# A change to a kernel

A Trainium2 kernel in Tile. Each change is traced through the code before it is run; then its result is given, and at the end why.

## The inputs

From the reference program:

~~~python
D_MODEL = 1024
BATCH = 1
SEQ = 512
DEPTH = 1
PLE_DIM = 256
EPS = 1e-6
SSD_HEADDIM = 64
SSD_INNER = D_MODEL
SSD_HEADS = SSD_INNER // SSD_HEADDIM
SSD_GROUPS = 2
SSD_STATE = 128
SSD_CONV = 4
SSD_CHUNK = 128
SSD_CONV_CH = SSD_INNER + 2 * SSD_GROUPS * SSD_STATE
CONF_CH = D_MODEL
CONF_KERNEL = 31
OFF_XBC = SSD_INNER
OFF_DT = OFF_XBC + SSD_CONV_CH
OFF_GLU = OFF_DT + SSD_HEADS
OFF_GATE = OFF_GLU + 2 * CONF_CH
N_IN = OFF_GATE + 2 * D_MODEL
N_GROUPS = 4
EXPERTS_PER_GROUP = 8
N_EXPERTS = N_GROUPS * EXPERTS_PER_GROUP
TOP_K = 2
D_EXPERT = 512
MOE_BLOCK = 256
kernel_name = 'hybrid_ssd_conformer_hmoe_block'
~~~

The reference program's inputs, by name, type and shape:

~~~text
x: float32 [1, 512, 1024]
p: float32 [1, 1, 512, 256]
norm_mix_g: float32 [1, 1024]
w_in: float32 [1, 1024, 6672]
ssd_conv_w: float32 [1, 4, 1536]
ssd_conv_b: float32 [1, 1536]
ssd_dt_bias: float32 [1, 16]
ssd_a_log: float32 [1, 16]
ssd_d: float32 [1, 16]
ssd_norm_g: float32 [1, 1024]
w_ssd_out: float32 [1, 1024, 1024]
conf_dw_w: float32 [1, 31, 1024]
conf_dw_b: float32 [1, 1024]
conf_ln_g: float32 [1, 1024]
conf_ln_b: float32 [1, 1024]
w_conf_out: float32 [1, 1024, 1024]
w_o: float32 [1, 1024, 1024]
norm_ffn_g: float32 [1, 1024]
router_group_w: float32 [1, 1024, 4]
router_group_b: float32 [1, 4]
router_expert_w: float32 [1, 1024, 32]
router_expert_b: float32 [1, 32]
expert_w_gate: float32 [1, 32, 1024, 512]
expert_w_up: float32 [1, 32, 1024, 512]
expert_w_down: float32 [1, 32, 512, 1024]
norm_ple_g: float32 [1, 1024]
w_ple_gate: float32 [1, 1024, 1024]
w_ple_proj: float32 [1, 256, 1024]
final_norm_g: float32 [1024]
~~~

## The kernel

This version passes the check below. Parts that the changes do not touch are left out, as marked.

~~~python
from collections import defaultdict
import math
from contextlib import ExitStack
import concourse.bass as bass
import concourse.tile as tile
from concourse import mybir
from concourse._compat import with_exitstack
F32 = mybir.dt.float32
F32R = mybir.dt.float32r
BF = mybir.dt.bfloat16
I32 = mybir.dt.int32
AF = mybir.ActivationFunctionType
# ... lines 13 to 45 left out
GROUPS = []
CAP = []
for _g in PLAN:
    GROUPS.append([])
    for _t in _g.split():
# ... lines 51 to 55 left out
        GROUPS[-1].append(_q)
# ... lines 57 to 69 left out
    0.0, 1.5, 0.5, 1.0, 2.5], lna=[1.0, 2.0, 1.0, 1.5, 2.0, 2.5, 1.5, 2.5], ln2=2.5, lnr=3.0, ln3=[3.5, 3.5,
    4.5, 5.0, 5.5, 5.5, 5.5, 6.0])
_o = 0
for _n, _w in (("slot", 2 * SL), ("desc", PER), ("sel", NEXP), ("rank", 2 * NEXP), ("addv", NEXP),
               ("eid", 1), ("cap", NEXP), ("cap0", NEXP), ("i2", SL)):
    _CST[_n] = (_o, _w)
    _o += _w
NCST = _o
class Parts:
    def __init__(self, tiles, n):
        self.tiles = tiles
        self.n = n
    def __getitem__(self, i):
        t = self.tiles[i[1] // self.n]
        return t[i[0], i[2]] if self.n == 1 else t[i[0], i[1] % self.n, i[2]]
class Timed:
    def __init__(self, eng, clock, cost):
        self.eng = eng
        self.clock = clock
        self.cost = cost
    def __getattr__(self, name):
        f = getattr(self.eng, name)
        def call(*a, **k):
            o = k["out"] if "out" in k else a[0] if a else None
            if o is not None and hasattr(o, "shape"):
                n = 1
                for v in o.shape[1:]:
                    n *= v
                self.clock[0] += self.cost(n, name)
            return f(*a, **k)
        return call
class Core:
    def __init__(self, nc):
        self.nc = nc
        self.pe = [0.0]
        self.dve = [0.0]
        self.vector = Timed(nc.vector, self.dve, lambda n, f: n / 960 + (0.13 if f == "scalar_tensor_tensor" else 0.07))
        self.tensor = Timed(nc.tensor, self.pe, lambda n, f: max(0.107, n / 2350))
    def __getattr__(self, name):
        return getattr(self.nc, name)
@with_exitstack
def tile_hybrid(ctx: ExitStack, tc: tile.TileContext, x, p, chan, rowv, rows, cst, w_in, w_ssd, w_conf, w_o,
                rw, eg, eu, ed, w_pg, w_pp, out, dbg=None):
    nc = Core(tc.nc)
    sb = ctx.enter_context(tc.tile_pool(name="sb", bufs=1))
    ps = ctx.enter_context(tc.tile_pool(name="ps", bufs=1, space=bass.MemoryType.PSUM))
    dr = ctx.enter_context(tc.tile_pool(name="dr", bufs=1, space=bass.MemoryType.DRAM))
    ctx.enter_context(tc.manual_schedule())
    def st(shape, dt, tag, bufs=1):
        return sb.tile(shape, dt, name=tag, tag=tag, bufs=bufs)
    def acc():
        return ps.tile([128, 512], F32, name="acc", tag="acc", bufs=6)
    def acc2():
        return ps.tile([128, 512], F32, name="acc2", tag="acc2", bufs=2)
    def mm(o, a, b, start, stop):
        nc.tensor.matmul(o, a, b, start=start, stop=stop)
        if b.dtype == F32:
            nc.pe[0] += max(0.1, 3 * o.shape[-1] / 2370)
    chv = st([128, NCHAN], F32, "chan")
    nc.gpsimd.dma_start(chv, chan)
    def ch(n, i, w=1):
        o = _CH[n][0]
        return chv[:, o + i:o + i + w]
    rwv = st([128, rowv.shape[1]], F32, "rowv")
    nc.gpsimd.dma_start(rwv, rowv.to_broadcast([128, rowv.shape[1]]))
    ident = st([128, 128], F32, "ident")
    nc.gpsimd.memset(ident, 0.0)
    nc.gpsimd.affine_select(out=ident, in_=ident, compare_op=OP.not_equal, fill=1.0, base=0,
                            pattern=[[-1, 128]], channel_multiplier=1)
    tri = st([128, 128], F32, "tri")
    nc.gpsimd.memset(tri, 1.0)
    nc.gpsimd.affine_select(out=tri, in_=tri, compare_op=OP.is_ge, fill=0.0, base=0,
                            pattern=[[1, 128]], channel_multiplier=-1)
    ones = st([128, 128], F32, "ones")
    nc.gpsimd.memset(ones, 1.0)
    identr = st([128, 128], F32R, "identr")
    nc.vector.tensor_copy(identr, ident)
    negm = st([128, 128], F32, "k2", 4)
    nc.gpsimd.memset(negm, 0.0)
    nc.gpsimd.affine_select(out=negm, in_=negm, compare_op=OP.is_ge, fill=-1e30, base=0,
# ... lines 150 to 155 stand in the diff
        x = st([128, w], F32, "rsx", 2)
        nc.vector.tensor_scalar(x, ss, 1.0 / n, EPS, op0=OP.mult, op1=OP.add)
        return x
    def rstd_of(x, w):
        i = st([128, w], I32, "rsi")
        nc.vector.tensor_scalar(i, x.bitcast(I32), 1, None, op0=OP.logical_shift_right)
        nc.vector.tensor_scalar(i, i, -1.0, 1597463007.0, op0=OP.mult, op1=OP.add)
        nc.vector.tensor_scalar(x, x, -0.5, None, op0=OP.mult)
        r = st([128, w], F32, "rst", 3)
        y = i.bitcast(F32)
        t = st([128, w], F32, "rsx", 2)
        for _ in range(3):
            if w == 1:
                nc.vector.scalar_tensor_tensor(t, y, x, y, op0=OP.mult, op1=OP.mult)
            else:
                nc.vector.tensor_mul(t, y, y)
                nc.vector.tensor_mul(t, t, x)
            nc.vector.scalar_tensor_tensor(r, t, 1.5, y, op0=OP.add, op1=OP.mult)
            y = r
        return r
    def split_t(dsth, dstl, src, g):
        if g is not None:
            nc.scalar.activation(dsth, src, AF.Copy, scale=g)
            nc.vector.scalar_tensor_tensor(dstl, src, g, dsth, op0=OP.mult, op1=OP.subtract)
        else:
            nc.scalar.copy(dsth, src)
            nc.vector.tensor_sub(dstl, src, dsth)
    pend = {}
    def page(shape, dt, key):
        v = pend.pop(key, None)
        if v is None:
            v = st([128, 4 * T], dt, "w", PAGES)
            pend[key] = v[:, 2 * T:]
            v = v[:, :2 * T]
        return v.rearrange("p (a b) -> p a b", b=shape[2]) if len(shape) == 3 else v
    def pages(n, dt):
        k = object()
        return Parts([page([128, 2, T], dt, k) for _ in range(n)], 2)
    al = slice(None)
    LAG = TUNE["lag"]
    LEAD = TUNE["lead"]
    units = []
    loads = []
    jobs = defaultdict(list)
    state = {"pairs": 0, "n": 0, "load": 0, "room": 4, "split": 0, "lo": 0, "credit": 0, "top": 0}
    def load(src, wide):
        loads.append(dict(src=src, wide=wide))
        return loads[-1]
    def unit(src, mms, cost=0.0, plain=False):
        srcs = [] if src is None else src if isinstance(src, list) else [src]
        units.append(dict(lds=[load(s, plain) for s in srcs], mms=mms, cost=cost, plain=plain))
        return len(units) - 1
    def job(n, f, *a):
        jobs[n].append((f, a))
    tasks = []
    def task(early, late, cost, f, *a):
        tasks.append((early, late, cost, f, a))
    def pump():
        while state["load"] < len(loads):
            ld = loads[state["load"]]
            if state["room"] <= (1 if ld["wide"] else 0):
                return
            src = ld["src"]()
            if ld["wide"]:
                state["room"] -= 2
                ld["t"] = st([128] + list(src.shape[1:]), F32, "w", PAGES)
            else:
                state["room"] -= 1
                ld["t"] = page([128] + list(src.shape[1:]), F32, "raw")
            nc.sync.dma_start(ld["t"], src)
            state["load"] += 1
    def free(n):
        state["room"] += n
    def split_hi():
        n = state["split"]
        if n >= len(units):
            return False
        u = units[n]
        if u["lds"] and not u["plain"]:
            ld = u["lds"][0]
# ... lines 236 to 241 left out
            u["wh"], u["wl"] = [page(list(u["raw"].shape), F32R, n) for _ in range(2)]
# ... lines 243 to 245 left out
    def split_lo():
# ... lines 247 to 250 left out
        u = units[n]
# ... lines 252 to 264 left out
    def fill_pe(n, room):
        while room > 0:
            t = min((t for t in tasks if t[0] <= n), key=lambda t: t[1], default=None)
            if t is None:
# ... lines 269 to 273 left out
    def after(u):
# ... lines 275 to 279 left out
        while True:
            t = min((t for t in tasks if t[0] <= n), key=lambda t: t[1], default=None)
            if t is None or (state["credit"] <= 0 and t[1] > n):
# ... lines 283 to 286 left out
    def step():
# ... lines 288 to 296 left out
        u = units[n]
# ... lines 298 to 301 left out
        elif u["mms"] is not None:
            u["mms"](u["wh"], u["wl"])
        after(u)
    def run(upto=None):
        while state["n"] < (len(units) if upto is None else upto):
            step()
# ... lines 308 to 321 left out
    def tokproj(key, w, ah, alo, n, done=None, pre=None):
        first = None
        for kb in range(4):
            def mms(wh, wl, kb=kb):
                if kb == 0:
                    P[key, n] = [acc() for _ in range(NT)]
                for c in range(NT):
# ... lines 329 to 335 left out
                    if kb == 3 and done is not None:
                        done(c)
            if kb == 3 and pre is not None:
                pre()
            i = unit(block(w, kb * 256, 256, n * 512, 512), mms)
            first = i if first is None else first
        return first
    xl, xn = [Parts([page([128, D], F32, "x") for _ in range(NT)], 1) for _ in range(2)]
# ... lines 344 to 366 left out
    cj = [None] * KD
# ... lines 368 to 391 left out
    live = [0]
# ... lines 393 to 434 left out
    def xbc(j):
# ... lines 436 to 453 left out
        def trans():
            if not xs:
                xs.extend(pages(2, F32) for _ in range(2))
# ... lines 457 to 476 left out
        pt = [None, None]
# ... lines 478 to 510 left out
        pt = acc()
# ... lines 512 to 520 left out
    def dt1():
# ... lines 522 to 525 left out
        nc.vector.tensor_add(raw, p2[:, :64].rearrange("p (c n) -> p c n", n=16), rwv[:, None, 0:16].to_broadcast(W))
# ... lines 527 to 532 left out
    def dt2():
# ... lines 534 to 551 left out
        nc.vector.scalar_tensor_tensor(dta, dt, -1.0, S["ea"][:, None, :].to_broadcast(W), op0=OP.mult, op1=OP.mult)
# ... lines 553 to 595 left out
    C = [dict() for _ in range(NT)]
# ... lines 597 to 604 left out
    def ssd_decay(c, q):
        cs = slice(c * 128, (c + 1) * 128)
        pg = acc()
        mm(pg, identr, negr[:, None, :].to_broadcast([128, 4, 128]), True, False)
        for i in range(4):
            hh = 4 * q + i
            mm(pg[:, i * 128:(i + 1) * 128], S["sl"][:, hh:hh + 1].to_broadcast([48, 128]), S["hm"][:, cs],
# ... lines 612 to 617 left out
    def ssd_mix(c, q):
        m = C[c]["m", q]
        g = q // 2
        nc.vector.tensor_tensor(m, m, C[c]["cb"][:, g:g + 1, :].to_broadcast([128, 4, 128]), op=OP.mult)
# ... lines 622 to 628 left out
    def ssd_skip(c):
        y = st([128, D], F32, "k4", 2)
        for g in range(2):
            gs = slice(g * 512, (g + 1) * 512)
            nc.vector.tensor_tensor(r3(y[:, gs]), r3(xs[g][al, c, al]),
                                    rwv[:, 32 + 8 * g:40 + 8 * g, None].to_broadcast(B8), op=OP.mult)
# ... lines 635 to 656 left out
    def ssd_carry(c, g):
# ... lines 658 to 662 left out
        else:
            nw = prev[g]
            nc.vector.tensor_tensor(r3(nw), r3(nw), S["cd"][:, c, g * 8:(g + 1) * 8, None].to_broadcast(B8), op=OP.mult)
# ... lines 666 to 681 left out
        pt = acc()
# ... lines 683 to 744 left out
    at = {}
    n = 0
    for w in seq:
        at[w] = n
# ... lines 749 to 784 left out
    def ln2():
# ... lines 786 to 788 left out
        nc.vector.tensor_tensor(t, ident[:, None, :].to_broadcast(w), r[:, :, None].to_broadcast(w), op=OP.mult)
# ... lines 790 to 823 left out
        pt = []
# ... lines 825 to 861 left out
    def p_tr(k):
        pt = acc()
        for c in range(NT):
            nc.tensor.transpose(pt[:, c * 128:(c + 1) * 128], pj["p"][:, c, k * 128:(k + 1) * 128], ident)
        if k == 0:
            pj["h"], pj["l"] = [page([128, 2, T], F32R, "ph") for _ in range(2)]
# ... lines 868 to 879 left out
    NO = len(units)
# ... lines 881 to 883 left out
    NB = len(units)
# ... lines 885 to 890 left out
    def rout_load():
        gf = st([128, D], F32, "bt")
        nc.gpsimd.dma_start(gf, rows[0:1, :].to_broadcast([128, D]))
# ... lines 894 to 896 left out
    def rout_scale():
        rws = R["rws"]
        nc.vector.tensor_tensor(rws, rws, ch("ffng", 0, KD)[:, :, None].to_broadcast([128, KD, 36]), op=OP.mult)
# ... lines 900 to 907 left out
        pt = acc()
# ... lines 909 to 952 left out
    def small(shape):
        n = 1
        for v in shape[1:]:
            n *= v
        b = next(b for b in banks if b[1] + n <= 512)
        v = b[0][:shape[0], b[1]:b[1] + n]
        b[1] += n
        if len(shape) == 3:
            v = v.rearrange("p (a b) -> p a b", b=shape[2])
        elif len(shape) == 4:
            v = v.rearrange("p (a b c) -> p a b c", b=shape[2], c=shape[3])
# ... lines 964 to 988 left out
    GW = {gi: QS * len(g) for gi, g in enumerate(GROUPS)}
# ... lines 990 to 994 left out
    def gu_unit(gi, q, i, kp):
        quad = GROUPS[gi][q]
        def mms(ws):
            if kp == 0:
                PG[gi, q, i] = acc()
            for kk in range(4):
                k = 4 * kp + kk
                strips(PG[gi, q, i], XT[gi, k // 2][:, k % 2, q * QS:(q + 1) * QS], [w[:, kk, :] for w in ws], quad,
                       k == 0, k == KD - 1)
        return unit([lambda b=m[0]: weights((eg, eu)[i], b)[:, 4 * kp:4 * kp + 4, :] for m in quad], mms, BT["mm"],
                    True)
    def d_unit(gi, q, fp):
        quad = GROUPS[gi][q]
# ... lines 1008 to 1025 left out
        pt = acc()
# ... lines 1027 to 1030 left out
        HT[gi, q] = t
    def one_hot(gi):
        if gi == 0:
            G["ohs"] = st([128, 2, NT, 2 * QS], F32R, "w", PAGES)
        return G["ohs"][:, gi % 2]
    def hot(gi, q):
        if q == 0:
            G["oh", gi] = one_hot(gi)
        for b, j0, ns in GROUPS[gi][q]:
            r = ns * ST
            o = q * QS + j0 * ST
            nc.vector.tensor_tensor(G["oh", gi][:, :, o:o + r], cs_("slot")[:, None, :r].to_broadcast([128, NT, r]),
                                    R["pos"][:, :, b:b + 1].to_broadcast([128, NT, r]), op=OP.is_equal)
    def hot_first(c):
        if c == 0:
            G["oh", 0] = one_hot(0)
        w = [128, 4, 2 * ST]
        nc.vector.tensor_tensor(G["oh", 0][:, c].rearrange("p (j s) -> p j s", s=2 * ST),
                                cs_("slot")[:, None, :2 * ST].to_broadcast(w),
                                R["pos"][:, c, :4, None].to_broadcast(w), op=OP.is_equal)
    def disp_mm(gi, kp, pt, a):
        w = GW[gi]
        for kk in range(2):
            k = 2 * kp + kk
            for c in range(NT):
                mm(pt[:, kk * w:(kk + 1) * w], R[("u2h", "u2l")[a]][:, c, k * 128:(k + 1) * 128],
                   G["oh", gi][:, c, :w], a == 0 and kk == 0 and c == 0, a == 1 and kk == 1 and c == NT - 1)
    def disp_out(gi, kp, pt):
        w = GW[gi]
        t = st([128, 2, w], F32, "cj", 9)
        nc.scalar.copy(t, pt[:, :2 * w].rearrange("p (k s) -> p k s", k=2))
        XT[gi, kp] = t
    def disp(gi, kp):
        pt = acc()
        for a in range(2):
            disp_mm(gi, kp, pt, a)
        disp_out(gi, kp, pt)
    def back(gi, q):
        oh = G["oh", gi]
        po = acc()
        for c in range(NT):
            mm(po[:, c * 128:(c + 1) * 128], oh[:, c, q * QS:(q + 1) * QS], identr, True, True)
        t = st([128, T], F32R, "glu", 3)
        nc.scalar.copy(t, po)
        G["oht", gi, q] = t
        pg = acc()
        for c in range(NT):
            for a in range(2):
                mm(pg[:, :NEXP], oh[:, c, q * QS:(q + 1) * QS], R["gat"][:, c, a], c == 0 and a == 0,
                   c == NT - 1 and a == 1)
        gt = st([128, 1], F32, "gt", 4)
        for b, j0, ns in GROUPS[gi][q]:
            for j in range(j0, j0 + ns):
                js = slice(j * ST, (j + 1) * ST)
                nc.vector.tensor_copy(gt[js], pg[js, b:b + 1])
        G["gt", gi, q] = gt
    def y_hi(gi, q, n):
        if n == 0:
            G["y", gi, q] = [st([128, D], F32R, t, b) for t, b in ((("ct", 1), ("btok", 1)), (("k4", 2), ("bt", 1)))[q]]
        ns = slice(n * 512, (n + 1) * 512)
        nc.scalar.activation(G["y", gi, q][0][:, ns], PY[gi, q][n], AF.Copy, scale=G["gt", gi, q])
    def y_lo(gi, q, n):
        a, b = G["y", gi, q]
        ns = slice(n * 512, (n + 1) * 512)
        nc.vector.scalar_tensor_tensor(b[:, ns], PY[gi, q][n], G["gt", gi, q], a[:, ns], op0=OP.mult, op1=OP.subtract)
    def combine(gi, c, n):
        po = acc()
        nq = len(GROUPS[gi])
        for q in range(nq):
            for a in range(2):
                mm(po, G["oht", gi, q][:, c * 128:(c + 1) * 128], G["y", gi, q][a][:, n * 512:(n + 1) * 512],
                   q == 0 and a == 0, q == nq - 1 and a == 1)
        hv = hh_["h"][:, c, n * 512:(n + 1) * 512]
        nc.vector.tensor_add(hv, hv, po)
    def p_unit(n):
        def mms(wh, wl):
            for c in range(NT):
                p_mm(c, wh, wl)
                p_out(n, c)
        return unit(lambda: w_pp.rearrange("(k p) n -> p k n", p=128)[:, :, n * 512:(n + 1) * 512], mms, 5.5)
# ... lines 1111 to 1122 stand in the diff
            for k in range(2):
                job(first - 3 + k, p_tr, k)
            job(first - 2, free, 2)
            job(first - 2, free, -8)
        for q in range(len(g)):
            for kp in range(2):
                for i in range(2):
                    u = gu_unit(gi, q, i, kp)
            job(u - 1, hid_act, gi, q)
            job(u, hid_mul, gi, q)
            job(u, fill_now, BT["fill"][0])
            job(u, hid_tr, gi, q)
            job(u, fill_now, BT["fill"][1])
            if last:
                job(u - 1, free, -2)
            for f in range(2):
                u = d_unit(gi, q, f)
            task(combined, u - 1, 1.4, back, gi, q)
            if last:
                job(u - 1, free, -2)
            for n in range(2):
                job(u, y_hi, gi, q, n)
                job(u, y_lo, gi, q, n)
        if last:
            for n in range(2):
                for c in range(NT):
                    job(u, combine, gi, c, n)
# ... lines 1150 to 1162 stand in the diff
    E = {}
    def e_sq(c, n):
        hv = hh_["h"][:, c, n * 512:(n + 1) * 512]
        j = st([128, 512], BF, "k2", 4)
        nc.scalar.activation(j, hv, AF.Square, accum_out=E["ss"][:, c, n:n + 1])
    def e_rstd(cs):
        t = st([128, len(cs)], F32, "dt")
        nc.vector.scalar_tensor_tensor(t, E["ss"][:, cs[0]:cs[-1] + 1, 1], 1.0 / D, E["x"][:, cs[0]:cs[-1] + 1],
                                       op0=OP.mult, op1=OP.add)
        return rstd_of(t, len(cs))
    def e_ms():
        E["x"] = st([128, NT], F32, "dtA")
        nc.vector.tensor_scalar(E["x"], E["ss"][:, :, 0], 1.0 / D, EPS, op0=OP.mult, op1=OP.add)
    def e_all():
        e_ms()
        E["r"] = st([128, NT], F32, "et")
        nc.vector.tensor_scalar(E["r"], e_rstd(range(NT)), 0.5, None, op0=OP.mult)
    def e_tr(k):
        if k == 0:
            E["h"] = st([128, KD, T], F32R, "uh")
            E["l"] = st([128, KD, T], F32R, "ul")
        pt = acc()
        for c in range(NT):
            nc.tensor.transpose(pt[:, c * 128:(c + 1) * 128], hh_["h"][:, c, k * 128:(k + 1) * 128], ident)
        split_t(E["h"][:, k, :], E["l"][:, k, :], pt, ch("pleg", k))
    def e_mm(o, c, k, wh, wl):
        cs = slice(c * 128, (c + 1) * 128)
        mm(o, E["h"][:, k, cs], wh, k == 0, False)
        mm(o, E["h"][:, k, cs], wl, False, False)
        mm(o, E["l"][:, k, cs], wh, False, k == KD - 1)
    def e_gate(c, n, pt, cols=slice(0, 512)):
        sg = st([128, T], F32, "k2", 4)[:, cols]
        nc.scalar.activation(sg, pt, AF.Tanh, scale=E["r"][:, c:c + 1])
        nc.vector.scalar_tensor_tensor(sg, sg, 1.0, pj["o", n, c // 2][:, c % 2, cols], op0=OP.add, op1=OP.mult)
        hv = hh_["h"][:, c, n * 512 + cols.start:n * 512 + cols.stop]
        nc.vector.tensor_add(hv, hv, sg)
    def e_gain(c):
        E["o", c] = page([128, D], F32, "eo")
        ns = slice(0, 512)
        nc.gpsimd.tensor_mul(E["o", c][:, ns], hh_["h"][:, c, ns], E["gf"][:, ns])
    def e_out(c, r):
        o = E["o", c]
        for n in range(2):
            ns = slice(n * 512, (n + 1) * 512)
            if n == 0:
                nc.scalar.activation(o[:, ns], o[:, ns], AF.Copy, scale=r)
            else:
                nc.vector.scalar_tensor_tensor(o[:, ns], hh_["h"][:, c, ns], r, E["gf"][:, ns], op0=OP.mult,
                                               op1=OP.mult)
            if c == NT - 1:
                nc.sync.dma_start(out[c * 128:(c + 1) * 128, ns], o[:, ns])
        if c < NT - 1:
            nc.sync.dma_start(out[c * 128:(c + 1) * 128, :], o)
    def e_unit(n, kb):
        def first(wh, wl):
            if kb == 0:
                P["pg", 0] = [acc() for _ in range(NT)]
            for c in range(NT):
                for kk in range(2):
                    e_mm(P["pg", 0][c], c, 2 * kb + kk, wh[:, kk, :], wl[:, kk, :])
        def second(wh, wl):
            E["w", kb] = wh, wl
            if kb < 3:
                return
            def prod(c, cols):
                pt = acc()[:, cols]
                for k in range(KD):
                    wh, wl = E["w", k // 2]
                    e_mm(pt, c, k, wh[:, k % 2, cols], wl[:, k % 2, cols])
                return pt
            al_ = slice(0, 512)
            for c in (0, 1):
                e_gate(c, 1, prod(c, al_))
                e_sq(c, 1)
            pt = prod(2, al_)
            r = e_rstd([0, 1])
            e_out(0, r[:, 0:1])
            e_gate(2, 1, pt)
            e_sq(2, 1)
            e_out(1, r[:, 1:2])
            hs = [(cols, prod(3, cols)) for cols in (slice(0, 256), slice(256, 512))]
            e_gate(3, 1, hs[0][1], hs[0][0])
            r2 = e_rstd([2])
            e_gate(3, 1, hs[1][1], hs[1][0])
            e_sq(3, 1)
            e_out(2, r2)
            e_out(3, e_rstd([3]))
        return unit(lambda: w_pg.rearrange("(k p) n -> p k n", p=128)[:, 2 * kb:2 * kb + 2, n * 512:(n + 1) * 512], first if n == 0 else second)
    NE = len(units)
    for n in range(2):
        for kb in range(4):
            e_unit(n, kb)
    for c in range(NT):
        job(NE + 4, lambda c=c: e_gate(c, 0, P["pg", 0][c]))
        job(NE + 5, e_gain, c)
        job(NE + 5, e_sq, c, 0)
    job(NE + 5, e_ms)
    pump()
    first_norm()
    split()
    split()
    state["top"] = len(units) - 1
    run(NB)
    h = hh_["h"]
# ... lines 1267 to 1272 stand in the diff
        return
    W4 = [128, NT, NGRP]
    W8 = [128, NT, PER]
    W48 = [128, NT, NGRP, PER]
    R["u2h"] = st([128, NT, D], F32R, "uh")
    R["u2l"] = st([128, NT, D], F32R, "ul")
    nc.vector.scalar_tensor_tensor(R["x"], R["ss"][:, :, 1], 1.0 / D, R["x"], op0=OP.mult, op1=OP.add)
    rs = rstd_of(R["x"], NT)
    def half(t, c, n):
        return t[:, c].rearrange("t (k p) -> t k p", k=KD)[:, :, n * 64:(n + 1) * 64]
    for n in range(2):
        for c in range(NT):
            nc.scalar.activation(half(R["u2h"], c, n), R["g", c, n].rearrange("t (k p) -> t k p", k=KD), AF.Copy,
                                 scale=rs[:, c:c + 1])
    def u2_lo(n, c):
        t = R.pop(("g", c, n)).rearrange("t (k p) -> t k p", k=KD)
        nc.vector.scalar_tensor_tensor(half(R["u2l"], c, n), t, rs[:, c:c + 1], half(R["u2h"], c, n),
                                       op0=OP.mult, op1=OP.subtract)
    lg = small([128, NT, 36])
    nc.vector.tensor_tensor(lg, R["pl"][:, :NT * 36].rearrange("p (c n) -> p c n", n=36),
                            rs[:, :, None].to_broadcast([128, NT, 36]), op=OP.mult)
    nc.vector.tensor_tensor(lg, lg, rwv[:, None, 48:84].to_broadcast([128, NT, 36]), op=OP.add)
    desc = cs_("desc")[:, None, :]
    def argmax1(v, n):
        w = [128, NT, n]
        mx_ = small([128, NT, 1])
        nc.vector.tensor_reduce(mx_, v, axis=AX.X, op=OP.max)
        e = small(w)
        nc.vector.tensor_tensor(e, v, mx_.to_broadcast(w), op=OP.is_equal)
        nc.vector.tensor_tensor(e, e, desc[:, :, PER - n:].to_broadcast(w), op=OP.mult)
        m2 = small([128, NT, 1])
        nc.vector.tensor_reduce(m2, e, axis=AX.X, op=OP.max)
        nc.vector.tensor_tensor(e, e, m2.to_broadcast(w), op=OP.is_equal)
        return mx_, e
    gl = lg[:, :, 0:NGRP]
    gm, gs = argmax1(gl, NGRP)
    ge = small(W4)
    nc.vector.tensor_sub(ge, gl, gm.to_broadcast(W4))
    nc.scalar.activation(ge, ge, AF.Exp)
    gsb = gs[:, :, :, None].to_broadcast(W48)
    t48 = small(W48)
    nc.vector.tensor_tensor(t48, lg[:, :, NGRP:].rearrange("p c (g i) -> p c g i", i=PER), gsb, op=OP.mult)
    ein = small(W8)
    nc.vector.tensor_reduce(ein, t48.rearrange("p c g i -> p c i g"), axis=AX.X, op=OP.add)
    m1v, s1h = argmax1(ein, PER)
    ein2 = small(W8)
    nc.vector.scalar_tensor_tensor(ein2, s1h, -1e38, ein, op0=OP.mult, op1=OP.add)
    m2v, s2h = argmax1(ein2, PER)
    ex = small([128, NT, 1])
    nc.vector.tensor_sub(ex, m2v, m1v)
    nc.scalar.activation(ex, ex, AF.Exp)
    a8 = small(W8)
    nc.vector.tensor_add(a8, s1h, s2h)
    asg = st([128, NT, NEXP], BF, "dtx", 4)
    nc.vector.tensor_tensor(asg.rearrange("p c (g i) -> p c g i", i=PER), a8[:, :, None, :].to_broadcast(W48), gsb,
                            op=OP.mult)
    pp = acc()
    for c in range(NT):
        o = pp[:, c * NEXP:(c + 1) * NEXP]
        mm(o, CS["tri"], asg[:, c, :], True, c == 0)
        for b in range(c):
            mm(o, CS["ones"], asg[:, b, :], False, b == c - 1)
    pw = st([128, NT, 2 * NEXP], F32, "cb", 2)
    posr = pw[:, :, :NEXP]
    nc.vector.tensor_mul(posr, pp[:, :NT * NEXP].rearrange("p (c e) -> p c e", e=NEXP), asg)
    R["pos"] = posr
    for c in range(NT):
        hot_first(c)
    for i in range(2 * NT):
        u2_lo(i // NT, i % NT)
    N2 = 2 * NEXP
    def order0():
        pc = acc()
        for c in range(NT):
            mm(pc[:, :NEXP], CS["ones"], asg[:, c, :], c == 0, c == NT - 1)
        R["pc"] = pc
    def order1():
        val = small([128, NEXP])
        nc.vector.scalar_tensor_tensor(val, R["pc"][:, :NEXP], float(NEXP), cs_("addv"), op0=OP.mult, op1=OP.add)
        vs = small([N2, NEXP])
        nc.vector.tensor_mul(vs, val[:N2], cs_("sel")[:N2])
        col = small([N2, 1])
        nc.vector.tensor_reduce(col, vs, axis=AX.X, op=OP.add)
        nc.vector.tensor_scalar(vs, val[:N2], col, None, op0=OP.is_gt)
        key = small([N2, 1])
        nc.vector.tensor_reduce(key, vs, axis=AX.X, op=OP.add)
        perm = small([N2, N2])
        nc.vector.tensor_scalar(perm, cs_("rank")[:N2], key, None, op0=OP.is_equal)
        R.update(col=col, perm=perm)
    def order2():
        pe_ = acc()
        mm(pe_[:, :NEXP], cs_("eid")[:NEXP].to_broadcast([NEXP, 128]), R["perm"][:NEXP, :NEXP], True, True)
        mm(pe_[:, NEXP:2 * NEXP], R["col"][:NEXP].to_broadcast([NEXP, 128]), R["perm"][:NEXP, :NEXP], True, True)
        R["pe"] = pe_
    def order3():
        eidf = small([128, NEXP])
        nc.vector.tensor_copy(eidf, R["pe"][:, :NEXP])
        eid = st([1, NEXP], I32, "wd")
        nc.vector.tensor_copy(eid, eidf[0:1])
        over = small([128, NEXP])
        nc.vector.tensor_sub(over, R["pe"][:, NEXP:2 * NEXP], cs_("cap"))
        R.update(eid=eid, eidf=eidf, over=over)
    def order4():
        gp = small([128, NT, 1])
        nc.vector.tensor_reduce(gp, ge, axis=AX.X, op=OP.add)
        nc.vector.reciprocal(gp, gp)
        den = small([128, NT, 1])
        nc.vector.tensor_scalar(den, ex, 1.0, None, op0=OP.add)
        nc.vector.reciprocal(den, den)
        w1 = small([128, NT, 1])
        nc.vector.tensor_mul(w1, den, gp)
        w2 = small([128, NT, 1])
        nc.vector.tensor_mul(w2, w1, ex)
        g8 = small(W8)
        nc.vector.tensor_tensor(g8, s1h, w1.to_broadcast(W8), op=OP.mult)
        nc.vector.tensor_tensor(ein2, s2h, w2.to_broadcast(W8), op=OP.mult)
        nc.vector.tensor_add(g8, g8, ein2)
        nc.vector.tensor_tensor(pw[:, :, NEXP:].rearrange("p c (g i) -> p c g i", i=PER),
                                g8[:, :, None, :].to_broadcast(W48), gsb, op=OP.mult)
    def order5():
        pt = acc()
        for c in range(NT):
            nc.tensor.transpose(pt[:N2, c * 128:(c + 1) * 128], pw[:, c, :], ident)
        pwt = st([N2, T], F32, "k2", 4)
        nc.scalar.copy(pwt, pt[:N2])
        R["pwt"] = pwt
    def order6():
        po = acc()
        for c in range(NT):
            mm(po[:, c * N2:(c + 1) * N2], R["pwt"][:, c * 128:(c + 1) * 128], R["perm"], True, True)
        R["po"] = po
    def order7():
        pov = R["po"][:, :NT * N2].rearrange("p (c n) -> p c n", n=N2)
        pos = small([128, NT, NEXP])
        nc.vector.tensor_copy(pos, pov[:, :, :NEXP])
        R["pos"] = pos
        gat = st([128, NT, 2, NEXP], F32R, "cb", 2)
        nc.vector.tensor_copy(gat[:, :, 0], pov[:, :, NEXP:])
        nc.vector.tensor_sub(gat[:, :, 1], pov[:, :, NEXP:], gat[:, :, 0])
        R["gat"] = gat
    def order8():
        ext = small([128, NEXP])
        nc.vector.tensor_scalar(ext, R["over"], 0.0, None, op0=OP.is_gt)
        for i in range(1, T // SL):
            nc.vector.scalar_tensor_tensor(ext, R["over"], 32.0 * SL * i, ext, op0=OP.is_gt, op1=OP.add)
        tot = small([128, 1])
        nc.vector.tensor_reduce(tot, ext, axis=AX.X, op=OP.add)
        ntot = st([1, 1], I32, "cd")
        nc.vector.tensor_copy(ntot, tot[0:1])
        icnt = small([128, 1])
        nc.vector.memset(icnt, 0.0)
        R.update(ext=ext, ntot=ntot, icnt=icnt)
    state["top"] = NE
    for i, f in enumerate((order0, order4, order1, order2, order3, order5, order6, order7, order8)):
        job(NB + (i + 1) // 2, f)
    pts = [acc() for _ in range(4)]
    for a in range(2):
        for k in range(4):
            disp_mm(0, k, pts[k], a)
    for k in range(4):
        disp_out(0, k, pts[k])
# ... lines 1434 to 1440 stand in the diff
    with tc.For_i(0, n_ext):
        bank = [st([128, 512], F32, "k2", 4), 0]
        banks.append(bank)
        cum = ext
        for sft in (1, 2, 4, 8, 16):
            nx_ = small(W32)
            nc.vector.tensor_copy(nx_[:, :sft], cum[:, :sft])
            nc.vector.tensor_add(nx_[:, sft:], cum[:, sft:], cum[:, :NEXP - sft])
            cum = nx_
        cpr = small(W32)
        nc.vector.tensor_sub(cpr, cum, ext)
        sel = small(W32)
        nc.vector.tensor_scalar(sel, cpr, icnt, None, op0=OP.is_le)
        sl2 = small(W32)
        nc.vector.tensor_scalar(sl2, cum, icnt, None, op0=OP.is_gt)
        nc.vector.tensor_mul(sel, sel, sl2)
        nc.vector.tensor_mul(sl2, sel, eidf)
        ef = small([128, 1])
        nc.vector.tensor_reduce(ef, sl2, axis=AX.X, op=OP.add)
        ei_t = st([1, 1], I32, "ea")
        nc.vector.tensor_copy(ei_t, ef[0:1])
        ereg = nc.sync.value_load(ei_t, min_val=0, max_val=NEXP - 1)
        base = small([128, 1])
        nc.vector.tensor_mul(sl2, sel, cpr)
        nc.vector.tensor_reduce(base, sl2, axis=AX.X, op=OP.add)
        nc.vector.tensor_sub(base, icnt, base)
        nc.vector.tensor_mul(sl2, sel, cs_("cap0"))
        nc.vector.tensor_reduce(ef, sl2, axis=AX.X, op=OP.add)
        nc.vector.scalar_tensor_tensor(base, base, float(SL), ef, op0=OP.mult, op1=OP.add)
        t4 = st([128, NT, NEXP], F32, "k2", 4)
        pcol = small([128, NT])
        nc.vector.tensor_tensor(t4, pos, sel[:, None, :].to_broadcast([128, NT, NEXP]), op=OP.mult)
        nc.vector.tensor_reduce(pcol, t4, axis=AX.X, op=OP.add)
        nc.vector.tensor_scalar(pcol, pcol, base, None, op0=OP.subtract)
        gcol = st([128, NT, 2], F32R, "nac")
        gc1 = small([128, NT])
        for a in range(2):
            nc.vector.tensor_tensor(t4, gat[:, :, a], sel[:, None, :].to_broadcast([128, NT, NEXP]), op=OP.mult)
            nc.vector.tensor_reduce(gc1, t4, axis=AX.X, op=OP.add)
            nc.vector.tensor_copy(gcol[:, :, a], gc1)
        oh = st([128, NT, SL], F32R, "m", 2)
        for c in range(NT):
            nc.vector.tensor_scalar(oh[:, c, :], cs_("slot")[:, :SL], pcol[:, c:c + 1], None, op0=OP.is_equal)
        xt = st([128, KD, 2, 2, SL // 2], F32R, "k4", 2)
        for k in range(KD):
            pt = acc()
            for a, u in enumerate((R["u2h"], R["u2l"])):
                for c in range(NT):
                    mm(pt[:, a * SL:(a + 1) * SL], u[:, c, k * 128:(k + 1) * 128], oh[:, c, :], c == 0, c == NT - 1)
            x_ = xt[:, k]
            nc.scalar.copy(x_.rearrange("p h a s -> p a h s"),
                           pt[:, :2 * SL].rearrange("p (a h s) -> p a h s", a=2, s=SL // 2))
        po = acc()
        for c in range(NT):
            mm(po[:SL, c * 128:(c + 1) * 128], oh[:, c, :], identr, True, True)
        oht = st([SL, T], F32R, "glu", 3)
        nc.scalar.copy(oht, po[:SL])
        pg = acc()
        for c in range(NT):
            mm(pg[:SL, :2], oh[:, c, :], gcol[:, c, :], c == 0, c == NT - 1)
        gt = st([SL, 1], F32, "gt", 4)
        nc.vector.tensor_copy(gt, pg[:SL, 0:1])
        nc.vector.tensor_add(gt, gt, pg[:SL, 1:2])
        def piece(w, shape, r0):
            t = st(shape, F32, "k4", 2)
            v = w[bass.ds(ereg, 1)].rearrange("o a n -> (o a) n")
            v = v.rearrange("(k p) n -> p k n", p=128) if w is ed else v.rearrange("(p k) n -> p k n", p=128)
            nc.sync.dma_start(t, v[:, r0:r0 + shape[1], :])
            v = t.rearrange("p k n -> p (k n)")
            r = []
            for i in range(2):
                a = st([128, 512], F32R, "cj", 9)
                nc.scalar.copy(a, v[:, i * 512:(i + 1) * 512])
                b = st([128, 512], F32R, "cj", 9)
                nc.vector.tensor_sub(b, v[:, i * 512:(i + 1) * 512], a)
                r.append((a, b))
            return r
        gu = []
        for w in (eg, eu):
            o = acc()
            for q in range(4):
                for kk, (wh, wl) in enumerate(piece(w, [128, 2, DE], 2 * q)):
                    k = 2 * q + kk
                    a = xt[:, k].rearrange("p h a s -> p (h a s)")
                    mm(o, a, wh, k == 0, False)
                    mm(o, a, wl, False, k == KD - 1)
            t = st([128, DE], F32, "k2", 4)
            nc.scalar.copy(t, o)
            gu.append(t)
        pt = acc()
        for i, v in enumerate(gu):
            for f in range(4):
                mm(pt[:, i * 256 + f * 64:i * 256 + (f + 1) * 64], v[:, f * 128:(f + 1) * 128], cs_("i2"), True, True)
        hd = st([128, 4, SL], F32, "k2", 4)
        nc.scalar.activation(hd, pt[:, :256].rearrange("p (f s) -> p f s", s=SL), AF.Silu)
        nc.vector.tensor_mul(hd, hd, pt[:, 256:].rearrange("p (f s) -> p f s", s=SL))
        hs = st([128, 4, 128], F32R, "m", 2)
        nc.scalar.copy(hs[:, :, :SL], hd)
        nc.vector.tensor_sub(hs[:, :, SL:], hd, hs[:, :, :SL])
        py = [acc2(), acc2()]
        for f in range(4):
            for n, (wh, wl) in enumerate(piece(ed, [128, 1, D], f)):
                mm(py[n], hs[:, f, :], wh, f == 0, False)
                mm(py[n], hs[:, f, :], wl, False, f == 3)
        tb = st([SL, D], F32, "bt")
        s2 = st([SL, D], F32, "k4", 2)
        for n in range(2):
            ns = slice(n * 512, (n + 1) * 512)
            nc.scalar.copy(tb[:, ns], py[n][SL:])
            nc.vector.tensor_add(s2[:, ns], py[n][:SL], tb[:, ns])
        ya = st([SL, D], F32R, "ct")
        nc.scalar.activation(ya, s2, AF.Copy, scale=gt)
        yb = st([SL, D], F32R, "btok")
        nc.vector.scalar_tensor_tensor(yb, s2, gt, ya, op0=OP.mult, op1=OP.subtract)
        for c in range(NT):
            for n in range(2):
                po = acc()
                for i, y in enumerate((ya, yb)):
                    mm(po, oht[:, c * 128:(c + 1) * 128], y[:, n * 512:(n + 1) * 512], i == 0, i == 1)
                hv = h[:, c, n * 512:(n + 1) * 512]
# ... lines 1561 to 1566 stand in the diff
        return
    E["ss"] = st([128, NT, 2], F32, "ss", 2)
    E["gf"] = st([128, D], F32, "bt")
    nc.gpsimd.dma_start(E["gf"], rows[1:2, :].to_broadcast([128, D]))
    for k in range(4):
        e_tr(k)
        if k < 3:
            split()
    for k in range(4, KD):
        job(NE + k // 2 - 2, e_tr, k)
    for c in range(NT):
        for n in range(2):
            job(NE + 1 + c // 2, e_sq, c, n)
    job(NE + 3, e_all)
    state["top"] = len(units) - 1
    run()
_INS = ["x", "p", "chan", "rowv", "rows", "cst", "w_in", "w_ssd_out", "w_conf_out", "w_o", "rw", "eg", "eu", "ed",
        "w_ple_gate", "w_ple_proj"]
def layout(i):
    import numpy as np
    def cols(v, w):
        v = np.asarray(v)
        return v.reshape(-1, 128, *v.shape[1:]).swapaxes(0, 1).reshape(128, w)
    a = {}
    a["x"] = np.asarray(i["x"])[0]
    a["p"] = np.asarray(i["p"])[0, 0]
    parts = [("mix", i["norm_mix_g"][0]), ("c4w", np.asarray(i["ssd_conv_w"])[0].T), ("c4b", i["ssd_conv_b"][0]),
             ("ssdg", i["ssd_norm_g"][0]), ("dww", np.asarray(i["conf_dw_w"])[0].T), ("dwb", i["conf_dw_b"][0]),
             ("lng", i["conf_ln_g"][0]), ("lnb", i["conf_ln_b"][0]), ("pleg", i["norm_ple_g"][0]),
             ("ffng", i["norm_ffn_g"][0])]
    a["chan"] = np.concatenate([cols(v, _CH[n][1]) for n, v in parts], axis=1)
    a["rowv"] = np.concatenate([np.asarray(i[n])[0] for n in ("ssd_dt_bias", "ssd_a_log", "ssd_d", "router_group_b",
                                                             "router_expert_b")])[None]
    a["rows"] = np.stack([np.asarray(i["norm_ffn_g"])[0], np.asarray(i["final_norm_g"])])
    e32 = np.arange(NEXP)
    p64 = np.arange(2 * NEXP)
    c = np.zeros((128, NCST), a["x"].dtype)
    def put(n, v):
        o, w = _CST[n]
        c[:len(v), o:o + w] = v
    put("slot", np.tile(np.arange(1, 2 * SL + 1), (128, 1)))
    put("desc", np.tile(np.arange(PER, 0, -1), (128, 1)))
    put("sel", p64[:, None] % NEXP == e32[None])
    put("rank", np.where(p64[:, None] // NEXP == p64[None] // NEXP, np.array(RANK)[p64 % NEXP][None], -1))
    put("addv", np.tile(31 - e32 + np.where(e32 < NFIX, (NFIX - e32) * 65536, 0), (128, 1)))
    put("cap", np.tile([32 * (c + 1) - 0.5 + (65536 * (NFIX - b) if b < NFIX else 0) for b, c in enumerate(CAP)],
                       (128, 1)))
    put("cap0", np.tile(CAP, (128, 1)))
    r = np.arange(128)[:, None]
    put("i2", 32 * (r // 64) + r % 32 == np.arange(SL)[None])
    put("eid", p64[:, None] % NEXP)
    a["cst"] = c
    a["rw"] = np.concatenate([np.asarray(i["router_group_w"])[0], np.asarray(i["router_expert_w"])[0]], axis=1)
    for n, s in (("w_in", "w_in"), ("w_ssd_out",) * 2, ("w_conf_out",) * 2, ("w_o",) * 2, ("eg", "expert_w_gate"),
                 ("eu", "expert_w_up"), ("ed", "expert_w_down"), ("w_ple_gate",) * 2, ("w_ple_proj",) * 2):
        a[n] = np.asarray(i[s])[0]
    return {n: np.ascontiguousarray(a[n]) for n in _INS}
def kernel(**inputs):
    import concourse.bacc as bacc
    from concourse.bass_utils import run_bass_kernel_spmd
    arrays = layout(inputs)
    nc = bacc.Bacc("TRN2", target_bir_lowering=False, num_devices=1)
    args = [nc.dram_tensor(n, arrays[n].shape, mybir.dt.from_np(arrays[n].dtype), kind="ExternalInput").ap()
            for n in _INS]
    args.append(nc.dram_tensor("out", (T, D), F32, kind="ExternalOutput").ap())
    with tile.TileContext(nc) as tc:
        tile_hybrid(tc, *args)
    r = run_bass_kernel_spmd(nc, [arrays], core_ids=[0])
    return r.results[0]["out"].reshape(1, T, D)
~~~

## The check

Each version is built for the chip and then run in the instruction-level simulator with its race detector on. The run must end, and the outputs must be finite and agree with the reference within bounds. A version can fail by a data race, a semaphore race, a deadlock, NaN or inf, wrong values, a read of memory that it has not written, or a refusal by the build. The simulator fills memory that was never written with NaN and refuses most reads of bytes that still belong to an earlier tile. Tile gives a tile its slot at its first write; tiles of one tag take their slots in the order in which the code first writes them, while other ready work may be reordered; a deadlock over slots is found when the kernel is built. The race detector takes semaphore waits and drains, with what follows from them, as order. Queue order serves between TensorE's matmuls and transposes, except in the row-tile case below; on another engine it does not order a compute instruction's write after an earlier compute instruction's read, whatever the distance. It also counts as data races, when nothing orders them, two engines on one PSUM bank and 32-partition quadrant, reads included; two matmuls from different row tiles of one tiling mode into one bank and quadrant; and two Pool instructions in which different Q7 cores both read or both write the same 16 partitions, the cores being counted from each operand's start partition. A wait on an engine's compute instruction covers its earlier compute instructions. Most reads of SBUF or PSUM bytes last written under another tensor's name are refused, padding included.

## Change 1, to the kernel above

~~~diff
--- before.py
+++ after.py
@@ -150,6 +150,11 @@
                             pattern=[[1, 128]], channel_multiplier=-1)
     negr = st([128, 128], F32R, "negr")
     nc.vector.tensor_copy(negr, negm)
+    def warm(n, pt=None):
+        pt = acc() if pt is None else pt
+        for _ in range(n):
+            nc.tensor.matmul(pt, identr, identr[:, None, :].to_broadcast([128, pt.shape[1] // 128, 128]), start=True,
+                             stop=True)
     def junk():
         return st([128, D], BF, "k2", 4)
     def mean_sq(ss, n, w):
@@ -1111,12 +1116,14 @@
     def fill_now(room):
         fill_pe(state["n"], room)
     combined = NB + 4
+    NL = None
     for gi, g in enumerate(GROUPS):
         last = gi == len(GROUPS) - 1
         first = len(units)
         if last:
             for n in range(2):
                 p_unit(n)
+            NL = len(units)
             job(first - 6, free, -2)
             job(first - 5, p_load)
             job(first - 5, free, -2)
@@ -1150,13 +1157,14 @@
             continue
         for n in range(2):
             for c in range(NT):
-                task(u + 1, u + 5, 0.23 * 2 * len(g), combine, gi, c, n)
+                task(u + 1, u + (5 if gi < len(GROUPS) - 2 else 2), 0.23 * 2 * len(g), combine, gi, c, n)
         combined = u + 5
         o = first + (BT["late"][0] if gi == 0 else BT["late"][1])
         for q in range(len(GROUPS[gi + 1])):
             job(o, hot, gi + 1, q)
         for kp in range(4):
-            task(o + 1, u, 0.115 * 16, disp, gi + 1, kp)
+            if gi < len(GROUPS) - 2:
+                task(o + 1, u, 0.115 * 16, disp, gi + 1, kp)
     for i in range(3):
         unit(None, None)
     NC = len(units)
@@ -1267,6 +1275,7 @@
     rout_tr(NT - 1, 1)
     for c in (2, 3):
         rout_mm(c, 1)
+    warm(21)
     if dbg == "h1":
         for c in range(NT):
             nc.sync.dma_start(out[c * 128:(c + 1) * 128, :], h[:, c, :])
@@ -1434,7 +1443,7 @@
         if k % 2:
             step()
             step()
-    run(NC)
+    run(NL)
     W32 = [128, NEXP]
     ext, ntot, icnt, eidf, pos, gat = (R[n] for n in ("ext", "ntot", "icnt", "eidf", "pos", "gat"))
     n_ext = nc.values_load(ntot, min_val=0, max_val=T * 2 // SL + NEXP)
@@ -1561,6 +1570,9 @@
                 nc.vector.tensor_add(hv, hv, po)
         nc.vector.tensor_scalar(icnt, icnt, 1.0, None, op0=OP.add)
     banks.remove(bank)
+    for kp in range(4):
+        disp(len(GROUPS) - 1, kp)
+    run(NC)
     if dbg == "moe":
         for c in range(NT):
             nc.sync.dma_start(out[c * 128:(c + 1) * 128, :], h[:, c, :])
~~~

### Trace

1. The diff, hunk by hunk.
 - `warm(n, pt)` is defined: matmuls of `identr` by `identr` into an "acc" bank.
 - `NL = len(units)` is recorded after the two `p_unit` calls of the last group.
 - Combine tasks of the last-but-one group get late `u + 2` instead of `u + 5`. Their `disp` tasks for the last group are dropped.
 - `warm(21)` is placed after the last `rout_mm`.
 - `run(NC)` before the overflow loop becomes `run(NL)`.
 - After `banks.remove(bank)` come four `disp(len(GROUPS) - 1, kp)` calls and `run(NC)`. Tags shared across the moved loop include "ct", "btok", "k4", "bt", "glu", "gt", "cj", "k2", "m", "acc" and "acc2".

2. Operands of `warm`. `pt` is [128, 512], so `pt.shape[1] // 128` = 4 and the moving operand is [128, 4, 128], 512 columns: one 2 KiB bank. `ssd_decay` issues the same form, `mm(pg, identr, negr[:, None, :].to_broadcast([128, 4, 128]), True, False)`, into a [128, 512] bank. Both inputs are F32R. `identr` is written by `nc.vector.tensor_copy(identr, ident)`, and `back` still reads it later, so its bytes are live. Legal.

3. Can the 21 writes race or corrupt another sum? All carry `start=True` and land in one full bank held by their own tile. The Trainium skill's PSUM page says `first_mm` clears bits over that bank only, on the quadrants written; another tile has another bank. Among themselves they are TensorE instructions at one full-array position, where MATMULs complete in program order. Nobody reads the tile, so NaN cannot come from it.

4. Can the extra "acc" tile block the ring of six? It is released after its own matmuls, which need nothing later. Afterwards come `pp = acc()`, then the four `pts`. `R["pl"]` is read by the `lg` line, emitted before `pp`. `pp` is read by `posr`, before `pts`. Whichever tile a slot must wait for, its reader is emitted earlier. No cycle shows in the printed lines.

5. Which units are run before the loop now? Let u be the last `d_unit` index of the last-but-one group. The two `p_unit` calls are u+1 and u+2, so NL = u+3. `run(NL)` steps while `state["n"] < u + 3`, thus up to u+2. The last group's `gu_unit` entries begin at u+3, after the loop.

6. Are combines of the last-but-one group finished before the loop overwrites their operands? The loop writes `ya` into "ct", `yb` into "btok", `tb` into "bt", `xt` into "k4" and `oht` into "glu". A combine left behind would read the old `G["y", ...]` after a successor in a one-slot tag: a deadlock. Tasks have early u+1, late u+2. `after` breaks only for `state["credit"] <= 0 and t[1] > n`; at n = u+2 the late value u+2 is not greater, so every one is drained even without credit. Their y inputs come from `job(u, y_hi, ...)` and `y_lo`, a unit earlier. With the old u+5 some could have been left; the new number closes it. The lines defining n in `after` are left out, but `state["n"]` before or after increment gives u+2 or u+3, both sufficient.

7. Other pending tasks at NL. `back` of the last group has early `combined` = u+5, so it cannot run before the loop; its "glu" and "gt" tiles come afterwards. `disp` tasks for the last group no longer exist, so none is doubled. Earlier groups' `disp` has late at their own u. Nothing is stranded.

8. Is `G["oh", last]` there for the moved `disp`? `hot` is a job at `o = first + BT["late"][1]`, with `first` that of the last-but-one group. The removed task ran from o+1 with late u, so o is meant to lie inside the group; the value of `BT` is left out. `G["ohs"]` is in tag "w", which the loop never allocates. Half `gi % 2` is not rewritten by a later group. `R["u2h"]` and `R["u2l"]`, tags "uh" and "ul", are replaced only in `e_tr`, after `run(NC)`.

9. Reads of `disp` and its output. For each kp, 2 × 2 × 4 = 16 matmuls go to one bank, start on a=0, kk=0, c=0; the kk=1 half finds bits cleared by that start and overwrites, as the PSUM page describes. `disp_out` then writes one "cj" tile; four fill `XT[last, 0..3]`. Loop pieces in "cj" (9 slots) are all consumed by loop matmuls, so the slots come free. `gu_unit` follows in `run(NC)`, after the writes.

10. Does the loop have its own inputs at NL? `order8` is job NB + 9 // 2 = NB+4, before the last groups, and it sets `ext`, `ntot`, `icnt`; `order7` sets `pos` and `gat`. `gat`, tag "cb", is read in the loop and again by `back` after it; no loop line allocates "cb". `eid` for later weight loads is in "wd", also untouched.

11. Prefetched weights across the loop. `pump` may have issued last-group loads into "w" pages before it. Each is gated by `room`, raised only by already emitted work, so none needs a release from after the loop. The loop's "k4" pieces are separate slots. Could the in-flight loads be lost at the back edge? Semaphores are Tile's to generate, and consumers after the loop still depend on those writes.

12. After the loop: last-group y tiles take "ct" and "btok" after the loop's readers; `E["gf"]` in "bt" is written after `run(NC)`. Values: `h` receives the loop's sums before the last group's instead of after. Both are in-place adds on `hv`, so only rounding order changes. With zero trips the same slots are simply free.

13. Weighing. The riskiest new access is the loop's reuse of "ct", "btok" and "glu" while the last-but-one group's combines still need them; it is closed by late `u + 2` against NL = u+3. The second is the moved `disp` with its one-hot in "w", closed by the absence of that tag in the loop. Residual doubt rests on left-out lines of `after`, `BT` and the hidden-layer tags. The forecast is a pass.

Verdict before the run: it passes the check (chance of passing: 80 in 100).

### Result

The version passed the check. It also gave the right result on a Trainium2 chip.

## Why change 1 passed

A near version deadlocked:

~~~text
DeadlockException: Deadlock detected!
Tile cj_7702 (needed by I-7541, BassTileLoopBlock from kernel.py::1448) is waiting for a slot of tag 'cj' (without tag= or offset=, a tile's tag is its name) of pool 'sb' (bufs=9); only 4 of that tag's slots are held (by cj_7057, cj_7083, cj_7213, cj_7232), but this control-flow block can't start until as many are free as its body uses.
If the tiles on a line above must be live at the same time, raise bufs= for their tag or give some of them another tag.
  line 1640, in kernel: with tile.TileContext(nc) as tc:
~~~

From that version to this one:

~~~diff
--- before.py
+++ after.py
@@ -151,8 +151,9 @@
     negr = st([128, 128], F32R, "negr")
     nc.vector.tensor_copy(negr, negm)
-    def warm(n):
-        pt = acc()
+    def warm(n, pt=None):
+        pt = acc() if pt is None else pt
         for _ in range(n):
-            nc.tensor.matmul(pt, identr, identr[:, None, :].to_broadcast([128, 4, 128]), start=True, stop=True)
+            nc.tensor.matmul(pt, identr, identr[:, None, :].to_broadcast([128, pt.shape[1] // 128, 128]), start=True,
+                             stop=True)
     def junk():
         return st([128, D], BF, "k2", 4)
@@ -1163,5 +1164,6 @@
             job(o, hot, gi + 1, q)
         for kp in range(4):
-            task(o + 1, u, 0.115 * 16, disp, gi + 1, kp)
+            if gi < len(GROUPS) - 2:
+                task(o + 1, u, 0.115 * 16, disp, gi + 1, kp)
     for i in range(3):
         unit(None, None)
@@ -1569,4 +1571,6 @@
         nc.vector.tensor_scalar(icnt, icnt, 1.0, None, op0=OP.add)
     banks.remove(bank)
+    for kp in range(4):
+        disp(len(GROUPS) - 1, kp)
     run(NC)
     if dbg == "moe":
~~~

The weak place is tag "cj" across the overflow loop. `disp_out` puts `XT[gi, kp]` in a nine-slot "cj" tile, and the loop's `piece` uses the same tag: four tiles a call, twelve calls, 48 a trip. With `run(NL)` the last group's `gu_unit` entries, the readers of `XT`, run only after the loop.

The near version still queued the last group's four `disp` tasks before the loop. Its message shows four "cj" slots held and BassTileLoopBlock waiting, since "this control-flow block can't start until as many are free as its body uses". The four are likely `XT` of the last group for kp 0 to 3; the message gives only ids. Five slots were free, and the readers that would release the other four stood behind the loop: a cycle.

Here `if gi < len(GROUPS) - 2:` drops those tasks, and `disp(len(GROUPS) - 1, kp)` after `banks.remove(bank)` fills the tiles once the loop is over, before `run(NC)` reads them. No `XT` tile of the last group then spans the loop. The deciding rule, that a loop needs its body's slots free at entry, comes from the message. The build found that deadlock, so no program reached a chip; the passing version was right there.

The trace in hindsight. Forecast right, real risk only partly closed. Steps 5, 7 and 9 placed the last group's units and the moved `disp` after the loop and named "cj", but step 9 asked only whether loop pieces release slots, never which "cj" tiles would be held when the loop starts. Step 13 credits the moved `disp` to tag "w" instead.

Step 6, "breaks only for", is false: the printed condition also holds when `t is None`, and the statement under it is left out. Steps 6, 8 and 11 rest on left-out lines: the rest of `after`, the values of `BT` and some callers of `free`, whose own body is printed. The pass settles that no combine or one-hot was stranded in the checked program. The other recounted numbers hold: NL = u+3, 16 matmuls per kp, NB+4.

To carry over. When a Tile loop is moved ahead of work that reads tiles made before it, list for each tag the loop body allocates from the tiles still held at its entry by readers after it; the loop starts only when as many slots are free as the tiles allocated in its body use.
